# A change to a kernel

A Trainium2 kernel in raw Bass. Each change is traced through the code before it is run; then its result is given, and at the end why.

## The inputs

From the reference program:

~~~python
D_MODEL = 1024
BATCH = 1
SEQ = 1024
DEPTH = 1
DEC_BATCH = 8
DEC_SEQ = 1
PAST_LEN = 4096
PAGE_SIZE = 128
A_HEADS = 4
A_DH = 64
B_HEADS = 4
B_DH = 64
CMP_BLOCK = 64
SEL_BLOCK = 64
TOPK_BLOCKS = 16
WINDOW = 512
C_HEADS = 4
C_DK = 32
C_DV = 64
C_RANK = 16
GLA_TAU = 16.0
GLA_CHUNK = 64
M_HEADS = 4
M_DH = 64
N_BRANCH = 4
BRANCH_W = 256
N_GROUPS = 4
E_PER_GROUP = 4
N_EXPERTS = N_GROUPS * E_PER_GROUP
TOP_IN_GROUP = 2
D_EXPERT = 256
N_BUCKETS = 32
MAX_DIST = 128
QBLK = 128
EPS = 1e-6
BIG = 1e9
N_IN = sum(w for _, w in IN_LAYOUT)
kernel_name = 'hybrid_sb_nsa_gla_hmoe_step'
~~~

The reference program's inputs, by name, type and shape:

~~~text
x_prompt: float32 [1, 1024, 1024]
x_sample: float32 [8, 1, 1024]
mem_prompt: float32 [1, 256, 1024]
cache_sb_k: float32 [1, 320, 128, 4, 64]
cache_sb_v: float32 [1, 320, 128, 4, 64]
cache_nsa_cmp_k: float32 [1, 320, 128, 64]
cache_nsa_cmp_v: float32 [1, 320, 128, 64]
cache_nsa_sel_k: float32 [1, 320, 128, 64]
cache_nsa_sel_v: float32 [1, 320, 128, 64]
cache_nsa_win_k: float32 [1, 8, 512, 64]
cache_nsa_win_v: float32 [1, 8, 512, 64]
state_gla: float32 [1, 8, 4, 32, 64]
cache_mem_k: float32 [1, 8, 256, 4, 64]
cache_mem_v: float32 [1, 8, 256, 4, 64]
page_table: int32 [8, 32]
norm_mix_g: float32 [1, 1024]
norm_ffn_g: float32 [1, 1024]
norm_mem_g: float32 [1, 1024]
w_in: float32 [1, 1024, 6556]
gla_gate_up: float32 [1, 16, 128]
gla_gate_b: float32 [1, 128]
gla_norm_g: float32 [1, 64]
nsa_pe_k: float32 [1, 64, 64]
nsa_pe_v: float32 [1, 64, 64]
nsa_phi_k: float32 [1, 64, 64]
nsa_phi_v: float32 [1, 64, 64]
nsa_qn_g: float32 [1, 64]
nsa_kn_g: float32 [1, 3, 64]
mem_qn_g: float32 [1, 64]
mem_kn_g: float32 [1, 64]
w_mem_kv: float32 [1, 1024, 512]
w_branch: float32 [1, 4, 256, 1024]
w_out: float32 [1, 1024, 1024]
rel_bias: float32 [32, 4]
w_grp: float32 [1, 1024, 4]
b_grp: float32 [1, 4]
w_rt: float32 [1, 1024, 16]
b_rt: float32 [1, 16]
w_eg: float32 [1, 16, 1024, 256]
w_eu: float32 [1, 16, 1024, 256]
w_ed: float32 [1, 16, 256, 1024]
~~~

## The kernel

This version passes the check below. Parts that the changes do not touch are left out, as marked.

~~~python
import math
from contextlib import ExitStack
import numpy as np
import concourse.bass as bass
from concourse import mybir
F32 = mybir.dt.float32
F32R = mybir.dt.float32r
I32 = mybir.dt.int32
U32 = mybir.dt.uint32
ALU = mybir.AluOpType
ACT = mybir.ActivationFunctionType
AX = mybir.AxisListType
D = 1024
KD = D // 128
SEQ = 1024
NT = SEQ // 128
NB = 8
NCOL = SEQ + NB
# ... lines 19 to 47 left out
def shape_constants():
# ... lines 49 to 91 left out
    at, out, cols = {}, [], 0
    for name, v in c.items():
        v = np.broadcast_to(v, (128, v.shape[1])).astype(np.float32)
        at[name] = (cols, v.shape[1])
        cols += v.shape[1]
# ... lines 97 to 126 left out
def build(nc, I, O, consts_at, C_d, OH_d, RO_d, stages):
    ctx = ExitStack()
    with ctx:
# ... lines 130 to 165 left out
        TT = sb("TT", [128, 8, SEQ])
        OT = sb("OT", [128, 8, NCOL])
# ... lines 168 to 170 left out
        small = sb("small", [128, SMALL])
# ... lines 172 to 182 left out
        wmem = TT[:, 0:4, :].rearrange("p a b -> p (a b)").rearrange("p (j n) -> p j n", j=KD)
        early = OT[:, 0:4, :].rearrange("p a b -> p (a b)")
# ... lines 185 to 230 left out
        km8 = TT[0:8, 5, :].rearrange("p (a b) -> p a b", a=8)
        oh8 = TT[0:8, 6, :].rearrange("p (a b) -> p a b", a=8)
        S0s = TT[:, 4, 0:512].rearrange("p (a b) -> p a b", a=8)
        S1s = TT[:, 4, 512:1024].rearrange("p (a b) -> p a b", a=8)
# ... lines 235 to 255 left out
        x_first = [xt, OT[:, 4, 0:SEQ], OT[:, 5, 0:SEQ]]
# ... lines 257 to 270 left out
        def _(sp_e):
# ... lines 272 to 287 left out
            load(TT[0:8, 6, :], C_d[0:8, c_late:c_late + 1024])
# ... lines 289 to 371 left out
        def _(act):
# ... lines 373 to 416 left out
            def tile(i, R, ahead=False, rows=False):
# ... lines 418 to 435 left out
                if i is not None:
                    cols = bass.ds(i * 128, 128)
                    act.wait_ge(qn_tp, m + 1)
                    A(TT[:, 0:8, cols], bank(0, 2).rearrange("p (a b) -> p a b", a=8), ACT.Copy)
# ... lines 440 to 467 left out
                if i is not None:
# ... lines 469 to 482 left out
                    A(OT[:, 4:8, cols], bank(7).rearrange("p (a b) -> p a b", a=4), ACT.Copy).then_inc(ot_evac, 1)
                else:
                    norm(k + 2, 128)
                    act.wait_ge(ot_tp, 1)
                    A(OT[:, 4:6, SEQ:NCOL], bank(7)[:, 0:256].rearrange("p (a b) -> p a b", a=2)[:, :, 0:8],
# ... lines 488 to 499 left out
        def _(dve):
# ... lines 501 to 542 left out
            def normed(i, R):
# ... lines 544 to 547 left out
                for half in range(2):
                    js = slice(4 * half, 4 * half + 4)
# ... lines 550 to 552 left out
            def tile(i, R, ahead=False, rows=False):
# ... lines 554 to 592 left out
                if i is not None:
# ... lines 594 to 597 left out
                    for h in range(4):
                        r = slice(32 * h, 32 * h + 32)
# ... lines 600 to 814 left out
            with pe.Fori(0, NT - 1) as i:
                tile(i, 128, ahead=True)
            tile(NT - 1, 128)
        stage1.close()
        stage_over()
        acur = [late_w]
        def big(*dims, r=128):
            n = int(np.prod(dims))
            v = arena[0:r, acur[0]:acur[0] + n]
            acur[0] += n
            assert acur[0] <= KD * NP1, acur[0]
            if len(dims) == 2:
                return v.rearrange("p (a b) -> p a b", a=dims[0])
            if len(dims) == 3:
                return v.rearrange("p (a b c) -> p a b c", a=dims[0], b=dims[1])
            return v
        bsel = big(NSEL, 4)
        bwin = big(NWIN, 4)
        bcmp = big(64)
        keep = acur[0]
        BS = big(4, SEQ)
        WB = big(4, 640)
        bc = big(30, 4)
        vc01 = big(30, 4)
        kcT = big(16)
        kcr = big(128, r=16)
        kcs = big(64, r=16)
        vcbd = big(256, r=64)
        kn1, kn2 = big(1, r=16), big(1, r=16)
        kn2j = big(64, r=16)
        ind_col = K("ind2", 64)[:, 0:1]
        after_bias = acur[0]
        OH1W = OHC + 128 * (NSEL - 1)
        OH2 = big(128 + 128 * NWIN + 64 + NEAR, r=33)
        near = big(4, NEAR)
        QAbd = [big(2, 2, 128) for _ in range(2)]
        QBbd = [big(2, 2, 128) for _ in range(2)]
        ring_at = acur[0]
        zab = [big(512) for _ in range(2)]
        spu = [big(512) for _ in range(2)]
        Rsum = [big(512) for _ in range(3)]
        au = [big(512) for _ in range(2)]
        cursor[0] = 0
        OH1 = small[0:33, 0:OH1W]
        sB = [tmp(1024) for _ in range(2)]
        pB = [tmp(1024) for _ in range(2)]
        pTB = [tmp(1024) for _ in range(2)]
        nmB = [tmp(1) for _ in range(2)]
        lB = tmp(2, 12)
        cB = tmp(2, 12)
        lcm, pcm, pcT = tmp(4, 16), tmp(4, 16), tmp(128, r=64)
        nmc = tmp(4)
        gB = tmp(NT, 12)
        oBs, oB2, oB3 = tmp(256), tmp(256), tmp(256)
        cursor[0] += 128
        idxf = tmp(NB)
        idx_pt = small[:, cursor[0]:cursor[0] + NB].bitcast(I32)
        idx_c = small[:, cursor[0] + NB:cursor[0] + NB + 9].bitcast(I32)
        cursor[0] += NB + 9
        assert cursor[0] <= SMALL - 1024
        cring = [small[:, 2048 * n:2048 * n + 2048] for n in range(3)]
# ... lines 876 to 882 stand in the diff
        names = ("pt_in", "idx_ready", "cmp_half", "c2_in", "oh_in", "oh2_in", "near_ps", "near_ready", "skew_out", "skew_in", "bias_ps", "bias_used", "bias_ready", "pm_done", "pm_ready", "km2_ready", "kc_done",
                 "kc_sq", "kc_r", "kc_n", "kc_tp", "kc_ready", "bd_zero", "bdA", "bdB", "z_done", "l_ready", "spA_ready",
                 "tri_done", "a_ready", "R_ready", "av_done", "oA_evac", "sc_done",
                 "s_ready", "p_ready2", "pt_tp", "pt_evac", "o_done", "gB_e", "gB_ready", "lc_done", "lc_ready",
                 "pc_exp", "pc_ready", "pc_tp", "pc_evac", "oc2_done", "oB_ready", "o_read", "oc2_read", "oB_tp", "oB_evac", "ch2A", "ch2V",
                 "ch2P")
        S2 = {n: sem(n) for n in names}
        units = [(t, kb) for t in range(NT) for kb in range(t, -1, -1)]
        jobs = [(t, h, kind) for t in range(NT) for kind in (0, 1) for h in range(4)]
        zbank = lambda u: bank((0, 1, 5)[u % 3])
        def span(t, kind):
            n = t + 1 if kind == 0 else min(t + 1, 5)
            return t + 1 - n, n
        stage2 = ExitStack()
        block = stage2.enter_context(nc.Block())
        @block.sync
        def _(sy):
            sy.dma_start(late, C_d[:, c_early:c_late]).then_inc(S2["c2_in"], 16)
            sy.dma_start(OH2, OH_d[:, OH1W:]).then_inc(S2["oh2_in"], 16)
            sy.dma_start(OH1, OH_d[:, 0:OH1W]).then_inc(S2["oh_in"], 16)
            sy.dma_start(idx_c, RO_d).then_inc(S2["pt_in"], 16)
            for s in range(4):
                sy.dma_start(idx_pt[s:128:4, :], I["page_table"].rearrange("b j -> j b")).then_inc(S2["pt_in"], 16)
            sy.wait_ge(S2["near_ready"], 2)
            sy.dma_start(skew_d.ap(), near).then_inc(S2["skew_out"], 16)
            sy.wait_ge(S2["skew_out"], 16)
            sy.dma_start(BS[:, :, 768:1024], bass.AP(skew_d, 127, [[4 * NEAR - 1, 128], [NEAR, 4], [1, 256]]))\
              .then_inc(S2["skew_in"], 16)
        @block.gpsimd
        def _(pool):
            G = nc.gpsimd
            def cmp_gather(g):
                if 3 <= g < NCA or g >= NCA + 2:
                    pool.wait_ge(S2["cmp_half"], 5 * (g - (2 if g < NCA else 1)))
                G.indirect_dma_start(cmp_buf(g), None, cmp_caches[g % 2],
                                     bass.IndirectOffsetOnAxis(ap=idx_all.bitcast(U32)[:, 9 * (g // 2) + 8:9 * (g // 2) + 9], axis=0))\
                 .then_inc(cmp_sem(g), 16)
            def cmp_sum(g):
                x = cmp_buf(g)
                pool.wait_ge(cmp_sem(g), 16 * cmp_turn(g))
                for n, w in enumerate((1024, 512, 256, 128, 64)):
                    dst = x[:, 0:w] if w > 64 else ksum[:, g // 2, g % 2, :]
                    G.tensor_tensor(dst, x[:, 0:w], x[:, w:2 * w], ALU.add).then_inc(S2["cmp_half"], 1)
                    pool.wait_ge(S2["cmp_half"], 5 * g + n + 1)
            CMP_AT = (0, 0, 0, 0, 0, 0, 4, 4)
# ... lines 928 to 933 stand in the diff
                if t >= 2:
                    pool.wait_ge(S2["z_done"], sum(1 for u in units if u[0] <= t - 2))
                for hh in range(2):
                    r = slice(64 * hh, 64 * hh + 64)
                    last = G.tensor_scalar(QAbd[t % 2][r, :, hh, :], TT[r, 0:2, cols], 0.125, None, ALU.mult)
                last.then_inc(S2["bdA"], 1)
                if not t:
# ... lines 941 to 946 stand in the diff
                    pool.wait_ge(S2["idx_ready"], 1)
                    pool.wait_ge(S2["bias_ps"], 1)
                for g0 in range(first, first + CMP_AT[t], 2):
                    for g in (g0, g0 + 1):
                        cmp_gather(g)
                    for g in (g0, g0 + 1):
                        pool.wait_ge(cmp_sem(g), 16 * cmp_turn(g))
                    for g in (g0, g0 + 1):
                        cmp_sum(g)
            for t in range(NT):
                cols = slice(t * 128, t * 128 + 128)
# ... lines 958 to 968 stand in the diff
                        pool.wait_ge(S2["av_done"], len(units))
                        pool.wait_ge(S2["R_ready"], len(units))
                    for g in range(NCA + t if t > 1 else NCA, NCA + t + 1):
                        cmp_gather(g)
                        cmp_sum(g)
        @block.tensor
        def _(pe):
            MM, TR = nc.tensor.matmul, nc.tensor.transpose
            ident = K("ident")
            lookups = [(4 * j, OH1[:, 1856 - 64 * j:1984 - 64 * j]) for j in range(30)]
            lookups += [(120 + 4 * r, OH1[:, OHC + 128 * r:OHC + 128 * r + 128]) for r in range(NSEL - 1)]
            lookups += [(120 + 4 * (NSEL - 1 + r), OH2[:, 128 * r:128 * r + 128]) for r in range(NWIN + 1)]
            def biases(x):
                if x in (2, 4):
                    pe.wait_ge(S2["oh2_in"], 16)
                    if x == 4:
                        pe.wait_ge(S2["near_ready"], 1)
                    o = 128 + 128 * NWIN + 64
                    for n in range(2):
                        h = x - 2 + n
                        last = MM(bank(6 + n)[:, 0:NEAR], tab[:, h:h + 1].broadcast_to([33, 128]), OH2[:, o:o + NEAR], start=True, stop=True)
                    last.then_inc(S2["near_ps"], 1)
                if x == 6:
                    pe.wait_ge(S2["near_ready"], 2)
                    for n in range(2):
                        last = MM(bank(7)[0:64, n:n + 1], pe_kv[:, n, :], ind_col, start=True, stop=True)
                    last.then_inc(S2["pm_done"], 1)
                if x == 7:
                    pe.wait_ge(S2["oh_in"], 16)
                    o = 128 + 128 * NWIN
                    MM(bank(6)[0:4, 320:384], tab[:, :], OH2[:, o:o + 64], start=True, stop=True)
                if 7 <= x < 15:
                    for at, rows in lookups[(x - 7) * 9:(x - 7) * 9 + 9]:
                        last = MM(bank(6)[:, at:at + 4], rows, tab[:, :], start=True, stop=True)
                    if x == 14:
                        last.then_inc(S2["bias_ps"], 1)
                if x == 9:
                    pe.wait_ge(S2["km2_ready"], 1)
                    for n in range(2):
                        last = MM(bank(7)[0:16, 64 * n:64 * n + 64], kmT[:, n, :], phi_kv[:, n, :], start=True, stop=True)
                    last.then_inc(S2["kc_done"], 1)
                if x == 13:
                    pe.wait_ge(S2["kc_n"], 1)
                    TR(bank(7)[:, 128:144], kcr[:, :], ident[0:16, 0:16])
                    MM(bank(7)[0:64, 192:256], K("rep16", 16), kcs[:, :], start=True, stop=True).then_inc(S2["kc_tp"], 1)
            pe.wait_ge(S2["bd_zero"], 1)
            for x in range(len(units) + 3):
                u = x - 1
                if x == 4:
                    pe.wait_ge(S2["c2_in"], 16)
                biases(x)
                if x < len(units):
                    t, kb = units[x]
                    z = zbank(x)
                    pe.wait_ge(S2["bdA"], t + 1)
                    if x >= 3:
                        pe.wait_ge(S2["a_ready"], x - 2)
                    for a in range(2):
                        last = MM(z[:, a * 256:a * 256 + 256], TT[:, 2 + a, kb * 128:kb * 128 + 128],
                                  QAbd[t % 2][:, a, :, :].rearrange("p a b -> p (a b)"), start=(a == 0), stop=False,
                                  skip_group_check=True)
                    if kb == t:
# ... lines 1031 to 1044 left out
                if 0 <= w:
# ... lines 1046 to 1049 left out
                    for h in range(4):
                        a, hh = h // 2, h % 2
                        last = MM(bank(2 + t % 2)[64 * hh:64 * hh + 64, a * 128:a * 128 + 128], VA[:, kb, h * 64:h * 64 + 64],
# ... lines 1053 to 1057 left out
            for j in range(len(jobs) + 3):
                if j < len(jobs):
                    t, h, kind = jobs[j]
                    k0, n = span(t, kind)
                    pe.wait_ge(S2["bdB"], t + 1)
                    if j >= 2:
                        pe.wait_ge(S2["s_ready"], j - 1)
                    for c in range(0, n * 128, 512):
                        w = min(512, n * 128 - c)
                        last = MM(bank(2 * (j % 2), 2)[:, c:c + w], QBbd[t % 2][:, h // 2, h % 2, :],
                                  TT[:, 6 + kind, k0 * 128 + c:k0 * 128 + c + w], start=True, stop=True)
# ... lines 1069 to 1087 left out
                    o = bank(6)[:, (kind * 4 + h) * 64:(kind * 4 + h) * 64 + 64]
                    for b in range(n):
                        last = MM(o, pTB[w % 2][:, b * 128:b * 128 + 128], vals[:, k0 + b, :], start=(b == 0),
                                  stop=(b == n - 1))
                    last.then_inc(S2["o_done"], 1)
                t, step = j // 8, j % 8
                if t >= 1 and step == (4 if t < NT else 2):
                    pe.wait_ge(S2["oB_ready"], t)
                    if t < NT:
                        pe.wait_ge(S2["lc_ready"], t + 1)
                    for a in range(2):
                        last = TR(bank(7)[:, a * 128:a * 128 + 128], oBs[:, a * 128:a * 128 + 128], ident)
                    last.then_inc(S2["oB_tp"], 1)
                if t < NT and step == 3:
                    if t:
                        pe.wait_ge(S2["oc2_read"], t)
                    for h in range(4):
                        last = MM(bank(7)[:, h * 16:h * 16 + 16], QBbd[t % 2][:, h // 2, h % 2, :], kcT, start=True, stop=True)
                    last.then_inc(S2["lc_done"], 1)
                if t < NT and step == 5:
                    pe.wait_ge(S2["pc_ready"], t + 1)
                    if t:
                        pe.wait_ge(S2["oB_evac"], t)
                    TR(bank(7)[0:64, 64:192], pcm.rearrange("p a b -> p (a b)"), ident).then_inc(S2["pc_tp"], 1)
                if t < NT and step == 7:
                    pe.wait_ge(S2["pc_evac"], t + 1)
                    MM(bank(7)[:, 192:448], pcT, vcbd, start=True, stop=True).then_inc(S2["oc2_done"], 1)
        @block.scalar
        def _(act):
            A = nc.scalar.activation
            chain = Chain(act, S2["ch2A"])
            nc.scalar.preload_act_table_set("natural_log_exp_and_others")
            A(gB[:, :, :], NGt[:, :, :], ACT.Exp, scale=-1.0).then_inc(S2["gB_e"], 1)
            for u in range(len(units) + 2):
                if u == 10:
                    act.wait_ge(S2["kc_done"], 1)
                    chain(A(kn2j, bank(7)[0:16, 0:64], ACT.Square, accum_out=kn1[:, :]))
                    chain(A(kn2[:, :], kn1[:, :], ACT.Ln, bias=eps[0:16, :], scale=1.0 / 64))
                    A(kn2[:, :], kn2[:, :], ACT.Exp, scale=-0.5).then_inc(S2["kc_r"], 1)
                if u < len(units):
                    z, buf = zbank(u), zab[u % 2]
                    act.wait_ge(S2["z_done"], u + 1)
                    if u >= 2:
                        act.wait_ge(S2["spA_ready"], u - 1)
                    chain(A(buf, z, ACT.Abs))
                    chain(A(buf, buf, ACT.Exp, scale=-1.0))
                    A(buf, buf, ACT.Ln, bias=one[:, :]).then_inc(S2["l_ready"], 1)
                v = u - 1
                if 0 <= v < len(units):
                    act.wait_ge(S2["tri_done"], v + 1)
                    if v >= 2:
                        act.wait_ge(S2["av_done"], v - 1)
                    A(au[v % 2], zbank(v), ACT.Exp).then_inc(S2["a_ready"], 1)
                w = u - 2
                if 0 <= w and units[w][1] == 0:
                    t = units[w][0]
                    act.wait_ge(S2["av_done"], w + 1)
                    A(OT[:, 0:2, t * 128:t * 128 + 128], bank(2 + t % 2)[:, 0:256].rearrange("p (a b) -> p a b", a=2),
                      ACT.Copy).then_inc(S2["oA_evac"], 1)
            for j in range(len(jobs) + 3):
                v = j - 2
# ... lines 1149 to 1154 stand in the diff
                    A(pTB[v % 2][:, 0:n * 128], bank(4, 2)[:, 0:n * 128], ACT.Copy).then_inc(S2["pt_evac"], 1)
                if j < len(jobs):
                    t, h, kind = jobs[j]
                    k0, n = span(t, kind)
                    act.wait_ge(S2["s_ready"], j + 1)
                    if j >= 2:
                        act.wait_ge(S2["pt_tp"], j - 1)
                    if j % 8 == 0 and t >= 2:
                        act.wait_ge(S2["oB_ready"], t - 1)
                    A(pB[j % 2][:, 0:n * 128], sB[j % 2][:, 0:n * 128], ACT.Exp, bias=nmB[j % 2],
                      accum_out=lB[:, t % 2, 4 + kind * 4 + h:5 + kind * 4 + h]).then_inc(S2["p_ready2"], 1)
# ... lines 1166 to 1171 stand in the diff
                    act.wait_ge(S2["lc_ready"], t + 1)
                    A(pcm, lcm, ACT.Exp).then_inc(S2["pc_exp"], 1)
                if t < NT and step == 5:
                    act.wait_ge(S2["pc_tp"], t + 1)
                    A(pcT, bank(7)[0:64, 64:192], ACT.Copy).then_inc(S2["pc_evac"], 1)
        @block.vector
        def _(dve):
            V = nc.vector
            chain = Chain(dve, S2["ch2V"])
            dve.wait_ge(S2["pt_in"], 80)
            chain(V.tensor_scalar(idxf, idx_pt, 32.0, None, ALU.mult))
            for b in range(NB):
                last = V.tensor_scalar(idx_all[:, 9 * b:9 * b + 8], idx_c[:, 0:8], idxf[:, b:b + 1], None, ALU.add)
            chain(last)
            chain(V.tensor_scalar(idxf, idx_pt, 4.0, None, ALU.mult))
            for b in range(NB):
                last = V.tensor_scalar(idx_all[:, 9 * b + 8:9 * b + 9], idx_c[:, 8:9], idxf[:, b:b + 1], None, ALU.add)
            last.then_inc(S2["idx_ready"], 1)
            dve.wait_ge(S2["gB_e"], 1)
            chain(V.tensor_scalar(gB[:, :, :], gB[:, :, :], 1.0, None, ALU.add))
            chain(V.reciprocal(gB[:, :, :], gB[:, :, :]))
            def biases(u):
                if u in (2, 4):
                    n = u // 2
                    dve.wait_ge(S2["near_ps"], n)
                    V.tensor_copy(near[:, u - 2:u, :], PS[:, 3072:4096].rearrange("p (h x) -> p h x", h=2)[:, :, 0:NEAR]).then_inc(S2["near_ready"], 1)
                if u == 7:
                    dve.wait_ge(S2["pm_done"], 1)
                    chain(V.tensor_copy(pe_mean[:, :], bank(7)[0:64, 0:2]))
                    for n in range(2):
                        last = V.tensor_scalar(kmT[:, n, :], kmT[:, n, :], pe_mean[:, n:n + 1], None, ALU.add)
                    last.then_inc(S2["km2_ready"], 1)
                if u == 11:
                    dve.wait_ge(S2["kc_r"], 1)
                    V.tensor_copy(kcs[:, :], bank(7)[0:16, 64:128])
                    chain(V.scalar_tensor_tensor(kcr[:, 0:64], bank(7)[0:16, 0:64], kn2[:, :], kn_cmp[0:16, :], ALU.mult, ALU.mult))
                    V.tensor_copy(kcr[:, 64:128], kcr[:, 0:64]).then_inc(S2["kc_n"], 1)
                if u == 14:
                    dve.wait_ge(S2["kc_tp"], 1)
                    V.tensor_copy(kcT[:, :], bank(7)[:, 128:144])
                    V.tensor_tensor(vcbd.rearrange("p (a b) -> p a b", a=4), bank(7)[0:64, None, 192:256].broadcast_to([64, 4, 64]),
                                    K("cbd", 64).rearrange("p (a b) -> p a b", a=4), ALU.mult).then_inc(S2["kc_ready"], 1)
                if u == 16:
                    dve.wait_ge(S2["bias_ps"], 1)
                    chain(V.tensor_copy(bc[:, :, :], bank(6)[:, 0:120].rearrange("p (a b) -> p a b", b=4)))
                    V.tensor_scalar(vc01[:, :, :], bc[:, :, :], -1e29, None, ALU.is_gt)
                    V.tensor_copy(bsel[:, :, :], bank(6)[:, 120:120 + 4 * NSEL].rearrange("p (a b) -> p a b", b=4))
                    V.tensor_copy(bwin[:, :, :], bank(6)[:, 120 + 4 * NSEL:120 + 4 * (NSEL + NWIN)].rearrange("p (a b) -> p a b", b=4))
                    V.tensor_copy(bcmp[0:4, :], bank(6)[0:4, 320:384]).then_inc(S2["bias_ready"], 1)
                if u == 18:
                    dve.wait_ge(S2["skew_in"], 16)
                    chain(V.tensor_copy(BS[:, :, 0:768], BS[:, :, 768:769].broadcast_to([128, 4, 768])))
                if u == 20:
                    chain(V.tensor_copy(WB[:, :, :], BS[:, :, 384:1024]))
                    chain(V.tensor_tensor(WB[:, :, 0:128], WB[:, :, 0:128], K("winneg")[:, None, :].broadcast_to([128, 4, 128]), ALU.add))
            for u in range(len(units) + 2):
                if u == 7:
                    dve.wait_ge(S2["c2_in"], 16)
                biases(u)
                if u < len(units):
                    t, kb = units[u]
                    dve.wait_ge(S2["l_ready"], u + 1)
                    if u >= 2:
                        dve.wait_ge(S2["tri_done"], u - 1)
                    V.scalar_tensor_tensor(spu[u % 2], zbank(u), 0.0, zab[u % 2], ALU.max, ALU.add)\
                        .then_inc(S2["spA_ready"], 1)
                    dve.wait_ge(S2["spA_ready"], u + 1)
                    if kb == t:
                        V.tensor_copy(Rsum[u % 3], spu[u % 2]).then_inc(S2["R_ready"], 1)
                    else:
# ... lines 1242 to 1247 stand in the diff
                if j < len(jobs):
                    t, h, kind = jobs[j]
                    k0, n = span(t, kind)
                    dve.wait_ge(S2["sc_done"], j + 1)
                    if j >= 2:
                        dve.wait_ge(S2["p_ready2"], j - 1)
                    strip = BS[:, h, 1024 - n * 128:1024] if kind == 0 or t < 4 else WB[:, h, :]
                    chain(V.tensor_tensor(sB[j % 2][:, 0:n * 128], bank(2 * (j % 2), 2)[:, 0:n * 128], strip, ALU.add))
                    V.tensor_reduce(nmB[j % 2], sB[j % 2][:, 0:n * 128], AX.X, ALU.max, negate=True).then_inc(S2["s_ready"], 1)
                t, step = j // 8, j % 8
                if step == 2 and t >= 1:
                    T = t - 1
                    dve.wait_ge(S2["p_ready2"], 8 * t)
                    chain(V.tensor_scalar(cB[:, T % 2, :], lB[:, T % 2, :], 1e-30, None, ALU.max))
                    chain(V.reciprocal(cB[:, T % 2, :], cB[:, T % 2, :]))
                    chain(V.tensor_tensor(cB[:, T % 2, :].rearrange("p (b h) -> p b h", b=3),
                                          cB[:, T % 2, :].rearrange("p (b h) -> p b h", b=3),
                                          gB[:, T, :].rearrange("p (h b) -> p b h", b=3), ALU.mult))
                    weight = lambda n: cB[:, T % 2, 4 * n:4 * n + 4][:, :, None].broadcast_to([128, 4, 64])
                    dve.wait_ge(S2["o_done"], 8 * t)
                    if T:
                        dve.wait_ge(S2["oB_tp"], T)
                    V.tensor_tensor(heads(oBs), heads(bank(6)[:, 0:256]), weight(1), ALU.mult)
                    V.tensor_tensor(heads(oB2), heads(bank(6)[:, 256:512]), weight(2), ALU.mult).then_inc(S2["o_read"], 1)
                    dve.wait_ge(S2["oc2_done"], t)
                    V.tensor_tensor(heads(oB3), heads(bank(7)[:, 192:448]), weight(0), ALU.mult).then_inc(S2["oc2_read"], 1)
                    dve.wait_ge(S2["o_read"], t)
                    chain(V.tensor_tensor(oBs, oBs, oB2, ALU.add))
                    dve.wait_ge(S2["oc2_read"], t)
                    V.tensor_tensor(oBs, oBs, oB3, ALU.add).then_inc(S2["oB_ready"], 1)
                if t < NT and step == 3:
                    dve.wait_ge(S2["lc_done"], t + 1)
                    if t:
                        dve.wait_ge(S2["pc_tp"], t)
                    j0 = 14 - 2 * t
                    chain(V.tensor_tensor(lcm, bank(7)[:, 0:64].rearrange("p (a b) -> p a b", a=4),
                                          bc[:, j0:j0 + 16, :].rearrange("p j h -> p h j"), ALU.add))
                    chain(V.tensor_reduce(nmc, lcm, AX.X, ALU.max))
                    V.tensor_tensor(lcm, lcm, nmc[:, :, None].broadcast_to([128, 4, 16]), ALU.subtract)\
                        .then_inc(S2["lc_ready"], 1)
                if t < NT and step == 4:
                    dve.wait_ge(S2["pc_exp"], t + 1)
                    j0 = 14 - 2 * t
                    chain(V.tensor_tensor(pcm, pcm, vc01[:, j0:j0 + 16, :].rearrange("p j h -> p h j"), ALU.mult))
                    V.tensor_reduce(lB[:, t % 2, 0:4], pcm, AX.X, ALU.add).then_inc(S2["pc_ready"], 1)
        stage2.close()
        stage_over()
        acur[0] = keep
        NR, NKR, NVR, NKT = 32, 3, 5, 5
        tpool = [TT[:, :, :].rearrange("p a b -> p (a b)"), 0]
        def tt(*dims, r=128):
            n = int(np.prod(dims))
            v = tpool[0][0:r, tpool[1]:tpool[1] + n]
            tpool[1] += n
            assert tpool[1] <= 8 * SEQ, tpool[1]
            return v if len(dims) == 1 else v.rearrange("p (a b) -> p a b", a=dims[0])
        Ks = [big(NSEL, 64) for _ in range(NKR)]
        Vs = [big(NSEL, 64) for _ in range(NVR)]
        Vs += [Ks[b % NKR] for b in range(NVR, NB)]
        WV = [tt(NWIN, 64) for _ in range(NVR)]
        MV = [tt(2, 256) for _ in range(NVR)]
        WK = [tt(NWIN, 64) for _ in range(2)]
# ... lines 1310 to 1391 left out
        def _(pool):
            G = nc.gpsimd
            for x in Ks + Vs[0:NVR]:
                G.memset(x[:, NR, :], 0.0)
            for x in WK + WV[0:NVR]:
                G.memset(x[:, 4, :], 0.0)
            G.memset(OT[:, 0:2, SEQ:NCOL], 0.0)
            G.memset(qpair, 0.0).then_inc(S3["zeroS"], 1)
            pool.wait_ge(S3["zeroS"], 1)
            def gather(dst, n, b, s):
                G.indirect_dma_start(dst[:, 0:NR, :].rearrange("p a b -> p (a b)"), None, sel_caches[n],
# ... lines 1403 to 1418 left out
        def _(pe):
# ... lines 1420 to 1509 left out
            for g in range(2):
# ... lines 1511 to 1513 left out
                four = [(b, slice(32 * (b % 4), 32 * (b % 4) + 4)) for b in range(4 * g, 4 * g + 4)]
# ... lines 1515 to 1535 left out
        def _(act):
# ... lines 1537 to 1550 left out
            def rows(b, g):
# ... lines 1552 to 1555 left out
                r, w = (slice(32 * (b % 4), 32 * (b % 4) + 8), 512) if g < NKT - 1 else (slice(32 * (b % 4), 32 * (b % 4) + 4), 128)
# ... lines 1557 to 1562 left out
            for n in range(2):
                r = slice(64 * n, 64 * n + 64)
# ... lines 1565 to 1583 left out
            for g in range(2):
                act.wait_ge(S3["samT_done"], g + 1)
                turned_rows = bank((0, 3)[g])[:, 0:256].rearrange("p (n j x h) -> p n h j x", n=2, j=4, h=4)
                for hh in range(2):
                    r = slice(64 * hh, 64 * hh + 64)
                    for n, at in enumerate((2, 6)):
                        A(OT[r, at:at + 2, SEQ + 4 * g:SEQ + 4 * g + 4], turned_rows[r, n, hh::2, :, 0], ACT.Copy)
# ... lines 1591 to 1707 left out
            for g in range(2):
                dve.wait_ge(S3["AB_done"], g + 1)
                for n in range(2):
                    V.tensor_copy(orows[:, 2 * g, n, :], bank(5 + 2 * g)[:, 0:64])
                chain(V.tensor_tensor(om4[:, g, :], bank((6, 1)[g])[:, 0:256], K("blk128"), ALU.mult))
                chain(V.tensor_reduce(orows[:, 2 * g + 1, 0, :], om4[:, g, :].rearrange("p (h d) -> p d h", h=4), AX.X, ALU.add))
                V.tensor_copy(orows[:, 2 * g + 1, 1, :], orows[:, 2 * g + 1, 0, :]).then_inc(S3["orow_ready"], 1)
        stageS.close()
        stage_over()
        first_stages.close()
        stage3 = ExitStack()
        def split_part(name, shape):
            return stage3.enter_context(nc.sbuf_tensor(name, shape, F32R))
        def sb3(name, shape):
            return stage3.enter_context(nc.sbuf_tensor(name, shape, F32))
        TC = NCOL // 3
        S0 = SEQ - 2 * TC
        hTh, hTl = split_part("rows_high", [128, KD, NCOL]), split_part("rows_low", [128, KD, NCOL])
        whigh = [split_part(f"gate_high{n}", [128, KD, 128]) for n in range(2)]
        wlow = [split_part(f"gate_low{n}", [128, KD, 128]) for n in range(2)]
        wgate = [sb3(f"gate{n}", [128, KD, 128]) for n in range(2)]
        c3 = sb3("c3", [128, 640])
        strict3, restart3, blk128 = c3[:, 0:128], c3[:, 128:384], c3[:, 384:640]
        om = sb3("om", [128, 256])
        wout = TT[:, :, :]
        wout_d = I["w_out"][0].rearrange("(k p) n -> p k n", p=128)
        flatT = TT[:, :, :].rearrange("p a b -> p (a b)")
        kring = [flatT[:, 1024 * n:1024 * n + 1024] for n in range(3)]
        vring = [flatT[:, 3072 + 1024 * n:4096 + 1024 * n] for n in range(3)]
        zAs = [flatT[:, 6144 + 256 * n:6400 + 256 * n] for n in range(2)]
        aAs = [flatT[:, 6656 + 256 * n:6912 + 256 * n] for n in range(2)]
        by_head3 = lambda v: v.rearrange("p (b h r) -> p b h r", b=2, h=4)
        by_row3 = lambda v: v.rearrange("p (g r) -> p g r", r=32)
        qA = [flatT[:, 7168 + 512 * n:7680 + 512 * n] for n in range(2)]
        cursor[0] = 0
        mT = tmp(KD, NCOL)
        hT = mT
        wbr = [tmp(2, 128) for _ in range(2)]
        sgm = [tmp(TC) for _ in range(2)]
        mtmp = tmp(TC)
        labA = tmp(256)
        Csuf = labA
        sg0s, oaT = tmp(KD, NB), tmp(2, NB)
        PARTS = ((0, 0, 4), (0, 4, 8), (1, 0, 8), (2, 0, 8))
        hT_in = [sem(f"hT_in{c}") for c in range(4)]
        gate_in = [sem(f"gate_in{n}") for n in range(2)]
        k_in, v_in = ([sem(f"{x}_page_in{n}") for n in range(3)] for x in "kv")
        q_in = [sem(f"q_in{n}") for n in range(2)]
        (gu_done, sg_ready, mrg_done, mtmp_ready, xhigh_ready, xlow_ready, whigh_ready, wlow_ready, c3_in, kA_used, vA_used, z_ready,
         lab_ready, suf_ready, X_done, w_ready, aA_ready, om_ready, oT_done, oaT_ready, w0_in, U0_done, ps_zero, wout0_in, chV3, chA3) = (
            sem("gates_" + n) for n in ("gu_done", "sg_ready", "mrg_done", "mtmp_ready", "xhigh_ready", "xlow_ready", "whigh_ready", "wlow_ready",
                             "c3_in", "kA_used", "vA_used", "z_ready", "lab_ready", "suf_ready", "X_done", "w_ready", "aA_ready", "om_ready",
                             "oT_done", "oaT_ready", "w0_in", "U0_done", "ps_zero", "wout0_in", "chV3", "chA3"))
        f32 = lambda v: v.bitcast(F32)
        br_d = I["w_branch"][0].rearrange("n (a p) d -> n p a d", p=128)
        sbk = I["cache_sb_k"][0].rearrange("n (s r) h d -> (n s) (r h d)", r=4)
        sbv = I["cache_sb_v"][0].rearrange("n (s r) h d -> (n s) (r h d)", r=4)
        NU = 96
        FIRST_V = 22
        LOGS, WEIGHTS = (18, 36, 54, 72), (21, 39, 57, 75)
        k_unit = lambda g: g * 72 // 64
# ... lines 1769 to 1775 stand in the diff
            def load(w):
                j, n = w // 4, w % 4
                if w >= 2:
                    sy.wait_ge(gu_done, 3 * (w - 1))
                sy.dma_start(wgate[w % 2][:, :, :], W1_d[:, :, NP1 + n * D + j * 128:NP1 + n * D + j * 128 + 128]).then_inc(gate_in[w % 2], 16)
                sy.dma_start(wbr[w % 2], br_d[n][:, :, j * 128:j * 128 + 128]).then_inc(gate_in[w % 2], 16)
            def queries(i):
                if i >= 2:
                    sy.wait_ge(kA_used, 16 * (i - 1))
                for b in range(2):
                    sy.dma_start(qA[i % 2][:, 256 * b:256 * b + 256], srow_d[2 * i + b:2 * i + b + 1, RQA:RQA + 256].broadcast_to([128, 256]))\
                      .then_inc(q_in[i % 2], 16)
            load(0)
            for n, (c, k0, k1) in enumerate(PARTS):
                cols = slice(c * TC, min(c * TC + TC, SEQ))
                sy.dma_start(hT[:, k0:k1, cols], hT_d[:, k0:k1, cols]).then_inc(hT_in[n], 16)
            queries(0)
            load(1)
            for n, name in enumerate(("strict3", "restart3", "blk128")):
                a, w = consts_at[name]
                dst = (strict3, restart3, blk128)[n]
                sy.dma_start(dst, C_d[:, a:a + w]).then_inc(c3_in, 16)
            queries(1)
            for w in range(2, 4 * KD):
                load(w)
                if w in (8, 14):
                    queries(2 + (w == 14))
            sy.wait_ge(kA_used, 64)
            sy.dma_start(wout[:, 0:3, :], wout_d[:, 0:3, :]).then_inc(wout0_in, 16)
            for a in range(2):
                sy.wait_ge(wlow_ready, 4 * KD - 1 + a)
                sy.dma_start(wgate[a][:, :, :].rearrange("p a b -> p (a b)"), I["w_branch"][0, 0, a * 128:a * 128 + 128, :]).then_inc(w0_in, 16)
            sy.wait_ge(wout0_in, 16)
        @block.gpsimd
        def _(pool):
            G = nc.gpsimd
            def keys(g):
                if g >= 3:
                    pool.wait_ge(kA_used, g - 2)
                G.indirect_dma_start(kring[g % 3], None, sbk, bass.IndirectOffsetOnAxis(
                    ap=idx_all.bitcast(U32)[:, 9 * (g // 8) + g % 8:9 * (g // 8) + g % 8 + 1], axis=0)).then_inc(k_in[g % 3], 16)
            def values(g):
                if g >= 3:
                    pool.wait_ge(vA_used, g - 2)
                G.indirect_dma_start(vring[g % 3], None, sbv, bass.IndirectOffsetOnAxis(
                    ap=idx_all.bitcast(U32)[:, 9 * (g // 8) + g % 8:9 * (g // 8) + g % 8 + 1], axis=0)).then_inc(v_in[g % 3], 16)
            pool.wait_ge(hT_in[1], 16)
            order = [(k_unit(g - 3), 0, g) for g in range(64)] + [(v_unit(g - 3), 1, g) for g in range(64)]
            for _, kind, g in sorted(order):
                (values if kind else keys)(g)
        @block.tensor
        def _(pe):
            MM = nc.tensor.matmul
            sums = [0]
            def values(g):
                b, c = g // 8, g % 8
                pe.wait_ge(v_in[g % 3], 16 * (g // 3 + 1))
                if c == 0:
                    pe.wait_ge(aA_ready, b // 2 + 1)
                    if b >= 2:
                        pe.wait_ge(om_ready, b - 1)
# ... lines 1837 to 1851 left out
            for u in range(NU):
# ... lines 1853 to 1861 left out
                cols = slice(c * TC, c * TC + TC)
                G, U = bank(u % 3)[:, 0:TC], bank(3 + u % 2)[:, 0:TC]
                for k in range(KD):
                    if u == 0 and k == 4:
                        pe.wait_ge(xlow_ready, 2)
                    MM(G, H[:, k, :], hTh[:, k, cols], start=(k == 0), stop=False)
                    MM(G, H[:, k, :], hTl[:, k, cols], start=False, stop=False)
                    MM(G, L[:, k, :], hTh[:, k, cols], start=False, stop=(k == KD - 1))
                if u >= 2:
                    pe.wait_ge(mrg_done, u - 1)
                for a in range(2):
                    last = MM(U, wbr[w % 2][:, a, :], OT[:, 2 * n + a, cols], start=(a == 0), stop=(a == 1))
# ... lines 1874 to 1876 left out
                for b in column_at[u]:
# ... lines 1878 to 1892 left out
        def _(act):
# ... lines 1894 to 1900 left out
            for n, (c, k0, k1) in enumerate(PARTS):
                act.wait_ge(hT_in[n], 16 if c < 2 else 17)
                cols = slice(c * TC, c * TC + TC)
                nc.scalar.copy(hTh[:, k0:k1, cols], hT[:, k0:k1, cols]).then_inc(xhigh_ready, 1)
            for u in range(NU):
# ... lines 1906 to 1934 left out
        def _(dve):
# ... lines 1936 to 1975 left out
            for n, (c, k0, k1) in enumerate(PARTS):
                cols = slice(c * TC, c * TC + TC)
                dve.wait_ge(xhigh_ready, n + 1)
                V.tensor_tensor(hTl[:, k0:k1, cols], hT[:, k0:k1, cols], f32(hTh[:, k0:k1, cols]), ALU.subtract).then_inc(xlow_ready, 1)
            dve.wait_ge(xlow_ready, 4)
            later = 0
            for u in range(NU):
                w, c = u // 3, u % 3
                j, n = w // 4, w % 4
                U = bank(3 + u % 2)[:, 0:TC]
                dst = mT[:, j:j + 1, c * TC:c * TC + TC]
                for b in column_at[u]:
# ... lines 1988 to 2008 left out
            dve.wait_ge(sg_ready, NU)
            chain(V.tensor_tensor(sg0s[:, :, :], sg0s[:, :, :], bank(7)[:, 64:128].rearrange("p (j b) -> p j b", j=KD), ALU.mult))
            dve.wait_ge(mrg_done, NU)
# ... lines 2012 to 2025 left out
        tT = OT
# ... lines 2027 to 2043 left out
        before = tmp(128)
# ... lines 2045 to 2056 left out
        rowA = TT[:, :, :].rearrange("p a b -> p (a b)")[:, 0:2 * NTS * 128].rearrange("p (n r) -> p n r", r=128)
# ... lines 2058 to 2063 left out
        C_ = lambda t: slice(t * 128, t * 128 + R_(t))
# ... lines 2065 to 2262 left out
        flatTT = TT[:, :, :].rearrange("p a b -> p (a b)")
        flatOT = OT[:, :, :].rearrange("p a b -> p (a b)")
# ... lines 2265 to 2305 left out
        def _(pool):
            G = nc.gpsimd
# ... lines 2308 to 2313 left out
            def gather(dst, src, idx, s, limit=None):
                skip = {} if limit is None else dict(bounds_check=limit, oob_is_err=False)
                G.indirect_dma_start(dst, None, src, bass.IndirectOffsetOnAxis(ap=idx.bitcast(U32), axis=0), **skip).then_inc(s, 16)
            def slot(q, n, first=False):
# ... lines 2318 to 2320 left out
                G.tensor_copy(idx5[n][:, None, :], slotI[:, bass.ds(q * 4 + n, 1), :]).then_inc(S5["idx_set"], 1)
# ... lines 2322 to 2487 left out
    arrays.update(shape_table=table, distance_table=distance_onehots(), row_table=row_offsets())
# ... lines 2489 to 2494 left out
~~~

## The check

Each version is built for the chip and then run in the instruction-level simulator with its race detector on. The run must end, and the outputs must be finite and agree with the reference within bounds. A version can fail by a data race, a semaphore race, a deadlock, NaN or inf, wrong values, a read of memory that it has not written, or a refusal by the build. The simulator fills memory that was never written with NaN and refuses most reads of bytes that still belong to an earlier tile.

## Change 1, to the kernel above

~~~diff
--- before.py
+++ after.py
@@ -876,7 +876,8 @@
         cmp_caches = [I[n][0].rearrange("n (s r) d -> (n s) (r d)", r=32) for n in ("cache_nsa_cmp_k", "cache_nsa_cmp_v")]
         NCA = 8
         late_ring = [arena[:, ring_at + 2048 * n:ring_at + 2048 * n + 2048] for n in range(2)]
-        cmp_buf = lambda g: cring[g % 3] if g < NCA else late_ring[g % 2]
+        free_rows = OT[:, 2:4, :].rearrange("p a b -> p (a b)")[:, 0:2048]
+        cmp_buf = lambda g: (cring[g % 3] if g < 6 else (cring[2], free_rows)[g - 6]) if g < NCA else late_ring[g % 2]
         cmp_in = [sem(f"cmp_in{n}") for n in range(5)]
         cmp_sem = lambda g: cmp_in[g % 3] if g < NCA else cmp_in[3 + g % 2]
         cmp_turn = lambda g: g // 3 + 1 if g < NCA else (g - NCA) // 2 + 1
@@ -928,6 +929,11 @@
             def off_diagonal(b):
                 G.memset(b[64:128, :, 0, :], 0.0)
                 return G.memset(b[0:64, :, 1, :], 0.0)
+            def query_blocks(t):
+                for hh in range(2):
+                    r = slice(64 * hh, 64 * hh + 64)
+                    last = G.tensor_copy(QBbd[t % 2][r, :, hh, :], TT[r, 4:6, t * 128:t * 128 + 128])
+                last.then_inc(S2["bdB"], 1)
             off_diagonal(QAbd[0]).then_inc(S2["bd_zero"], 1)
             for t in range(NT):
                 cols = slice(t * 128, t * 128 + 128)
@@ -941,6 +947,9 @@
                     for b in (QAbd[1], QBbd[0], QBbd[1]):
                         last = off_diagonal(b)
                     last.then_inc(S2["bd_zero"], 1)
+                if t == 1:
+                    for t2 in range(2):
+                        query_blocks(t2)
                 first = sum(CMP_AT[0:t])
                 if CMP_AT[t]:
                     pool.wait_ge(S2["bdA"], t + 1)
@@ -958,11 +967,7 @@
                 if t >= 2:
                     pool.wait_ge(S2["sc_done"], 8 * (t - 1))
                     pool.wait_ge(S2["lc_done"], t - 1)
-                for a in range(2):
-                    for hh in range(2):
-                        r = slice(64 * hh, 64 * hh + 64)
-                        last = G.tensor_copy(QBbd[t % 2][r, a, hh, :], TT[r, 4 + a, cols])
-                last.then_inc(S2["bdB"], 1)
+                    query_blocks(t)
                 if t:
                     pool.wait_ge(S2["bdB"], t + 1)
                     if t == 1:
@@ -1149,6 +1154,8 @@
                 if 0 <= v < len(jobs):
                     t, h, kind = jobs[v]
                     n = span(t, kind)[1]
+                    if not v:
+                        act.wait_ge(S2["cmp_half"], 35)
                     act.wait_ge(S2["pt_tp"], v + 1)
                     if v >= 2:
                         act.wait_ge(S2["o_done"], v - 1)
@@ -1166,6 +1173,8 @@
                 t, step = j // 8, j % 8
                 if t >= 1 and step == (4 if t < NT else 2):
                     act.wait_ge(S2["oB_tp"], t)
+                    if t == 1:
+                        act.wait_ge(S2["cmp_half"], 5 * NCA)
                     A(OT[:, 2:4, (t - 1) * 128:t * 128], bank(7)[:, 0:256].rearrange("p (a b) -> p a b", a=2),
                       ACT.Copy).then_inc(S2["oB_evac"], 1)
                 if t < NT and step == 3:
@@ -1242,6 +1251,7 @@
                         dve.wait_ge(S2["R_ready"], u)
                         V.tensor_tensor(Rsum[u % 3], Rsum[(u - 1) % 3], spu[u % 2], ALU.add).then_inc(S2["R_ready"], 1)
             dve.wait_ge(S2["bias_ready"], 1)
+            dve.wait_ge(S2["cmp_half"], 30)
             def heads(ap):
                 return ap.rearrange("p (a b) -> p a b", b=64)
             for j in range(len(jobs) + 3):
@@ -1769,7 +1779,7 @@
         v_unit = lambda g: FIRST_V + g * 72 // 64
         keys_at = {u: [g for g in range(64) if k_unit(g) == u] for u in range(NU)}
         values_at = {u: [g for g in range(64) if v_unit(g) == u] for u in range(NU)}
-        column_at = {u: [b for b in range(NB) if v_unit(8 * b + 7) + 1 == u] for u in range(NU)}
+        column_at = {u: [b for b in range(NB) if v_unit(8 * b + 7) + 2 == u] for u in range(NU)}
         block = stage3.enter_context(nc.Block())
         @block.sync
         def _(sy):
~~~

### Trace

1. The diff, hunk by hunk.
 - `free_rows`/`cmp_buf`: g 0–5 keep `cring[g % 3]`, g 6 takes `cring[2]`, g 7 takes 2048 columns of `OT[:, 2:4, :]`.
 - `query_blocks(t)` is defined: two Pool copies TT rows 4:6 to `QBbd[t % 2]`, then `bdB` +1.
 - The first Pool loop at t == 1 calls it for 0 and 1.
 - The second Pool loop drops the four copies and calls it only for t >= 2.
 - ACT waits `cmp_half` 35 before its first `pTB` write.
 - ACT waits `cmp_half` 40 before its first `OT[:, 2:4]` write.
 - DVE waits `cmp_half` 30 before the jobs.
 - `column_at` moves from `v_unit(8b+7) + 1` to `+ 2`.

2. Shapes. `OT` is [128, 8, 1032], so two rows flatten to 2064 columns and 2048 fit. The slice covers row 2 entirely and row 3 up to column 1016. `cmp_sum` slices 0:1024, 1024:2048 and so on are all inside, in SBUF, legal for GpSimd. `QBbd[..][r, :, hh, :]` and `TT[r, 4:6, ...]` are both [64, 2, 128], the form the QA write already has. No tensor is added.

3. Buffers against gathers. Is `cring[2]` free when g = 6 is gathered? `cmp_gather(6)` itself waits only `5 * (6 - 2)` = 20, which is sum 3, while the previous user of `cring[2]` is now g = 5. At t = 7 the loop runs g0 = 4: gathers 4 and 5, both arrivals, then sums 4 and 5. The last line of sum 5 is `pool.wait_ge(S2["cmp_half"], 5 * g + n + 1)` = 30. Only then does g0 = 6 begin, so the older, weaker wait is covered by that one. Gather 4 reuses `cring[1]` after sum 1, and gather 3 reuses `cring[0]` after its wait of 5.

4. Semaphores of the gathers. g 6 is on `cmp_in[0]`, turn 3, target 48. g 7 is on `cmp_in[1]`, turn 3, target 48. Earlier gathers on each (0, 3 and 1, 4) were fully awaited, so no two in flight share a semaphore. The Trainium skill's DMA page warns of exactly that sharing; here it does not arise.

5. Waits lost by moving `bdB`. Before, `bdB` >= 1 came after all eight sums, so every job access to `small` followed them. Now `bdB` reaches 2 before any gather. From the `tmp` order, `sB` is `small` 0:2048 = `cring[0]`, `pB` is 2048:4096 = `cring[1]`, `pTB` is 4096:6144 = `cring[2]`.
 - `sB`, written by DVE: users g 0, 3. The wait of 30 covers sums 0–5.
 - `pB`, written by ACT after `s_ready` j+1, which DVE raises after its 30. Users g 1, 4, covered.
 - `pTB`, written by ACT: users g 2, 5, 6. The wait of 35 at v = 0 means sum 6 is complete, and it precedes the write on the same queue.
 - `nmB`, `lB`, `lcm`, `pcm` lie above 6144, outside the ring.
 Sums are serial through their own waits, so 30, 35 and 40 each name one event.

6. `OT[:, 2:4]`. First stage-2 writer printed: ACT at t == 1, step 4, after `cmp_half` 40, hence after sum 7. Later evacuations follow it. Could someone need bytes that gather 7 overwrites? `early` sits in OT rows 0:4 in stage 1. The constant `ident` is used throughout the jobs while evacuations fill rows 2:4, so it lives elsewhere. Placement of the triangle constant is left out, but its use at the first units comes before `c2_in` is awaited at x == 4, and rows 0:2 are overwritten from t = 0. Nothing printed puts it in rows 2:4. Columns 1024:1032 of rows 2 and 3 are written in stage S by `A(OT[r, at:at + 2, SEQ + 4 * g:...])` with at = 2, before stage 3 reads them.

7. `QBbd` written early. `off_diagonal` on `QBbd[0]` and `[1]` runs at t = 0; the copies at t = 1 touch the complementary partition and slot quarters, so no Pool core reads or overwrites another core's bytes. PE gates on `bdB` t+1, raised by the last copy, the same pattern as `bdA`. TT rows 4:6 have no printed writer in stage 2. For t >= 2 the reuse waits `sc_done` 8(t-1) and `lc_done` t-1 stand before the call: t = 2 needs jobs 0–7 and one lc product; t = 7 needs 48 and 6. The order is complete.

8. `bdB` count: 2 from the first loop, then six more, total 8; PE's last wait is 8. At t = 1 Pool's `wait_ge(bdB, 2)` is met, then `av_done` and `R_ready` 36 guard `late_ring` over `zab`/`spu`/`Rsum`/`au`. Gathers are 8, 9 at t = 1 and 10–15 after.

9. Did `bdB` also cover PSUM handovers into the jobs? Its old predecessors were `z_done` 21, `bias_ps`, `idx_ready` and the sums; none is an `oA_evac` or a late read of z. Any guard for banks 2 and 3 lies in omitted lines and never rested on `bdB`.

10. Deadlock. DVE's 30 needs Pool at t = 7, which needs `z_done` 21, produced inside the unit loops before DVE blocks. ACT's 35 and 40 need only gathers 6 and 7. Pool enters the second loop afterwards. Nothing in sums 0–7 waits on a job.

11. Stage 3. `v_unit(8b+7)` = 29 + 9b, so columns move from 30 + 9b to 31 + 9b: 31, 40, ... 94. All are below NU = 96, so none is dropped. Values of b+1 begin at `v_unit(8b+8)` = 31 + 9b, the same unit. Previously column b finished a unit earlier. Does values(8(b+1)) overwrite sums that DVE still reads for b? `values` at c == 0 waits `om_ready` b - 1, meaning b - 2 is read: a two-deep arrangement. For b = 2 at unit 40 it waits 1, raised at unit 31. The bank lines 1837–1851 and the DVE lines 1988–2008 are left out. If both parities shared one bank and quadrant, DVE's read of b would meet PE's write of b+1; separate banks or quadrants are safe. This stays open.

12. Circular wait there? PE unit 31 needs `aA_ready` 1 (weights at 21) and presumably `om_ready` 1 from DVE's unit 31, which needs products issued by unit 29. Both can proceed. Weights at 39, 57, 75 no longer coincide with a column, and `aAs` slots are two pairs deep.

13. Weighing. Each order that `bdB` used to carry is restored by the 30, 35 and 40 waits, matched to the exact ring users. The riskiest printed access is gather 6 into `cring[2]`, closed by sum 5's final wait of 30. What remains is the unseen bank choice in stage 3, where a conflict is possible but the two-deep `om_ready` wait points against it. The forecast is a pass.

Verdict before the run: it passes the check (chance of passing: 77 in 100).

### Result

The version passed the check.

## Why change 1 passed

A near version failed with a data race:

~~~text
RaceCondition: Single-core race (core 0)
WRITE(small) without proper synchronization with prior op READ(small) which is Pool instruction #117, but this WRITE is only synchronized with Pool instructions through #98.
Prior Instruction I-1616 :  PL TensorTensor wait:S[cmp_half]>=34 out=[dt.float32@small_set+9600:[[10240, 128], [1, 64]]] in=[dt.float32@small_set:[[10240, 128], [1, 64]], dt.float32@small_set+64:[[10240, 128], [1, 64]]] op=AluOpType.add  update:S[cmp_half]++1
[cut]
~~~

From that version to this one:

~~~diff
--- before.py
+++ after.py
@@ -877,5 +877,6 @@
         NCA = 8
         late_ring = [arena[:, ring_at + 2048 * n:ring_at + 2048 * n + 2048] for n in range(2)]
-        cmp_buf = lambda g: cring[g % 3] if g < NCA else late_ring[g % 2]
+        free_rows = OT[:, 2:4, :].rearrange("p a b -> p (a b)")[:, 0:2048]
+        cmp_buf = lambda g: (cring[g % 3] if g < 6 else (cring[2], free_rows)[g - 6]) if g < NCA else late_ring[g % 2]
         cmp_in = [sem(f"cmp_in{n}") for n in range(5)]
         cmp_sem = lambda g: cmp_in[g % 3] if g < NCA else cmp_in[3 + g % 2]
@@ -1154,4 +1155,6 @@
                     t, h, kind = jobs[v]
                     n = span(t, kind)[1]
+                    if not v:
+                        act.wait_ge(S2["cmp_half"], 35)
                     act.wait_ge(S2["pt_tp"], v + 1)
                     if v >= 2:
@@ -1171,4 +1174,6 @@
                 if t >= 1 and step == (4 if t < NT else 2):
                     act.wait_ge(S2["oB_tp"], t)
+                    if t == 1:
+                        act.wait_ge(S2["cmp_half"], 5 * NCA)
                     A(OT[:, 2:4, (t - 1) * 128:t * 128], bank(7)[:, 0:256].rearrange("p (a b) -> p a b", a=2),
                       ACT.Copy).then_inc(S2["oB_evac"], 1)
@@ -1247,4 +1252,5 @@
                         V.tensor_tensor(Rsum[u % 3], Rsum[(u - 1) % 3], spu[u % 2], ALU.add).then_inc(S2["R_ready"], 1)
             dve.wait_ge(S2["bias_ready"], 1)
+            dve.wait_ge(S2["cmp_half"], 30)
             def heads(ap):
                 return ap.rearrange("p (a b) -> p a b", b=64)
~~~

The place most easily broken is the DVE job write to `sB`. `query_blocks(t2)` now raises `bdB` before the Pool gathers, so the jobs no longer start behind the eight sums. `sB` is `small` 0:2048, the bytes of `cring[0]`. `dve.wait_ge(S2["cmp_half"], 30)` puts sums 0 to 5 before the first write, and the new `cmp_buf` sends g = 6 to `cring[2]` and g = 7 to `free_rows`, so no later sum uses `cring[0]` or `cring[1]`.

The near version kept `cring[g % 3]` for g < 8 and had none of the three `cmp_half` waits. The printed prior read waits `cmp_half` >= 34 = 5·6 + 4, so it is the last add of sum 6. It reads `small` 0:128 in `cring[0]`. The writer is not named; likely it is DVE's first `sB[0]` add.

In this version `pB` follows through `s_ready`, `pTB` waits 35 (sum 6 done), and `OT[:, 2:4]` waits 40 (sum 7 done). The deciding rule, which the message applies: a compute engine's write must be synchronized with another engine's prior reads of its bytes, and here it was ordered with Pool only through #98.

The trace in hindsight. The forecast was right. Step 5 decided it: it names the ordering that `bdB` used to carry and matches 30 and 35 to the users of each ring slot. Step 3 adds that gather 6 follows sum 5. Step 13 ranks gather 6 into `cring[2]` as riskiest, while the near run failed on a write over `cring[0]`, which step 5 had already closed.

Step 6 (what else lives in `early`), step 9 (guards of banks 2 and 3) and step 11 (the bank chosen in `values`) rested on left-out lines. The pass settles all three for the simulator only; nothing was run on a chip.

To carry over. When a change raises a semaphore earlier than work it used to follow, list every buffer that aliases that work's scratch, and check that each first writer now waits, itself or through the signal of an engine that waited, for the count reached by the last user of those exact bytes.
